# A change to a kernel

A Trainium2 kernel in raw Bass. Each change is traced through the code before it is run; then its result is given, and at the end why.

## The inputs

From the reference program:

~~~python
D_MODEL = 1024
BATCH = 1
SEQ = 512
DEPTH = 1
DEC_BATCH = 8
DEC_SEQ = 16
PAST_LEN = 512
CHUNK = 64
D_CONV = 1024
CONV_W = 3
N_RET_HEADS = 4
RET_DK = 256
RET_DV = 512
D_RET_QK = N_RET_HEADS * RET_DK
D_RET_V = N_RET_HEADS * RET_DV
D_FF = 2816
ROPE_BASE = 10000.0
LN_EPS = 1e-5
GN_EPS = 1e-6
ALPHA = (2 * DEPTH) ** 0.25
BETA = (8 * DEPTH) ** -0.25
SPLITS = (D_CONV, D_CONV, D_CONV, D_RET_QK, D_RET_QK, D_RET_V, D_RET_V, D_MODEL, D_MODEL)
D_IN = sum(SPLITS)
kernel_name = "hybrid_shortconv_retention_macaron_deepnorm_step"
_drawn_inputs = setup_inputs
def setup_inputs(seed: int = 0) -> dict:
    key = jax.random.key(seed)
    ks = jax.random.split(key, 24)
    f32 = jnp.float32
    def nrm(k, shape, scale):
        return jax.random.normal(k, shape, f32) * scale
    def gain(k):
        return 1.0 + nrm(k, (DEPTH, D_MODEL), 0.02)
    def bias(k):
        return nrm(k, (DEPTH, D_MODEL), 0.02)
    col_scale = jnp.concatenate([
        jnp.full((n,), BETA if i in (2, 5) else 1.0, f32) for i, n in enumerate(SPLITS)])
    return {
        "x_prompt": nrm(ks[0], (BATCH, SEQ, D_MODEL), 1.0),
        "x_sample": nrm(ks[1], (DEC_BATCH, DEC_SEQ, D_MODEL), 1.0),
        "cache_conv": nrm(ks[2], (DEPTH, DEC_BATCH, CONV_W - 1, D_CONV), 1.0),
        "state_ret": nrm(ks[3], (DEPTH, DEC_BATCH, N_RET_HEADS, RET_DK, RET_DV), 1.0),
        "ln1_g": gain(ks[4]),
        "ln1_b": bias(ks[5]),
        "ffn1_w_up": nrm(ks[6], (DEPTH, D_MODEL, 2 * D_FF), D_MODEL ** -0.5),
        "ffn1_w_down": nrm(ks[7], (DEPTH, D_FF, D_MODEL), BETA * D_FF ** -0.5),
        "w_in": nrm(ks[8], (DEPTH, D_MODEL, D_IN), D_MODEL ** -0.5) * col_scale,
        "conv_w": nrm(ks[9], (DEPTH, CONV_W, D_CONV), CONV_W ** -0.5),
        "w_conv_br": nrm(ks[10], (DEPTH, D_CONV, D_MODEL), BETA * D_CONV ** -0.5),
        "w_ret_br": nrm(ks[11], (DEPTH, D_RET_V, D_MODEL), BETA * D_RET_V ** -0.5),
        "w_out": nrm(ks[12], (DEPTH, D_MODEL, D_MODEL), BETA * D_MODEL ** -0.5),
        "ln2_g": gain(ks[13]),
        "ln2_b": bias(ks[14]),
        "ffn2_w_up": nrm(ks[15], (DEPTH, D_MODEL, 2 * D_FF), D_MODEL ** -0.5),
        "ffn2_w_down": nrm(ks[16], (DEPTH, D_FF, D_MODEL), BETA * D_FF ** -0.5),
        "ln3_g": gain(ks[17]),
        "ln3_b": bias(ks[18]),
    }
def setup_inputs(seed=0):
    import zlib
    import numpy as np
    out = dict(_drawn_inputs(seed))
    spreads = {}
    factors = {'ln2_g': 2.717, 'ln2_b': 2.836, 'ln3_g': 2.875, 'ln3_b': 2.903}
    for name, (base, spread) in spreads.items():
        noise = np.random.default_rng([zlib.crc32(name.encode()), seed]).standard_normal(out[name].shape)
        drawn = base * np.exp(spread * noise) if base else spread * noise
        out[name] = __import__('jax').numpy.asarray(drawn.astype(out[name].dtype))
    for name, factor in factors.items():
        out[name] = (out[name] * factor).astype(out[name].dtype)
    return out
~~~

## The kernel

This version passes the check below. Parts that the changes do not touch are left out, as marked.

~~~python
from contextlib import ExitStack
import concourse.bass as bass
import numpy as np
from concourse import mybir
D = 1024
NP, NS_, TS = 512, 8, 16
NT = NP + NS_ * TS
TT = NT // 128
PT = NP // 128
HALF = NT // 2
KT = D // 128
D_FF = 2816
FT = D_FF // 128
PAIRS = 10
GROUPS = (2, 4, 4, 4, 4, 4)
H, DK, DV = 4, 256, 512
PAST_LEN = 512
ALPHA = 2.0 ** 0.25
LN_EPS, GN_EPS = 1e-5, 1e-6
ROPE_BASE = 10000.0
EARLY = 3
FIRST_UNITS = 4
FIRST_HI = 4
IDLE_START = 24
LEVEL = 512
ADDED = 2
LEAD = 1
X_PIECES = [(half, range(k, k + 2)) for half in range(2) for k in range(0, KT, 2)]
NSPL = 3
FFN_CHUNKS = 4 + FT
QUADS = 2 * PAIRS
NQRAW = 2
HEAD_CHUNKS = 9
SWISH_TILES = 3
GATE_UNITS = 6
CHUNKS = 2 * FFN_CHUNKS + GATE_UNITS + KT + H * HEAD_CHUNKS + KT
HEAD_BANKS = 62
SECOND, LAST = FFN_CHUNKS, CHUNKS - FFN_CHUNKS
# ... lines 39 to 45 stand in the diff
            [c for c in range(SECOND, LAST - OUT_PARTS)] + [LAST - OUT_PARTS + n for n in OUT_LATE] +
            [c for c in range(LAST, CHUNKS)])
RELEASES = release_order()
def released(c):
    return RELEASES.index(c) + 1
def slots():
    holds, out = [None] * NSPL, []
    for c in range(CHUNKS):
        if c in EXTRA_SLOT:
            out.append(EXTRA_SLOT[c])
            continue
        r = min(range(NSPL), key=lambda n: -1 if holds[n] is None else released(holds[n]))
        holds[r] = c
        out.append(r)
    return out
SLOTS = slots()
def slot_of(c):
    return SLOTS[c]
def used_before(c):
    earlier = [e for e in range(c) if SLOTS[e] == SLOTS[c]]
    return released(earlier[-1]) if earlier else 0
# ... lines 67 to 73 stand in the diff
    return sum(SLOTS[e] == SLOTS[c] and e not in BY_ACT for e in range(FIRST_HI, c + 1))
PROJECTIONS = [(what, j) for j, more in enumerate((("s0", "s1", "gc1"), ("s2", "s3", "gr1"), ("s4", "gc2", "gr2"),
                                                 ("s5", "gc3")))
               for what in ("cc", "ch", "q", "k") + more + ("cb",)]
QUAD_COUNT = (QUADS, len(PROJECTIONS), QUADS)
QUAD_START = (0, QUADS, QUADS + len(PROJECTIONS))
QUAD_GROUP = (4, len(PROJECTIONS), 4)
PROJ = QUAD_START[1]
PROJ_BANKS = 2 * 4 + 3 * QUADS + 2 * TT * len(GROUPS) + 2 * TT + 2 * 4
HEADS_BANKS = PROJ_BANKS + 3 * len(PROJECTIONS) + 1 + 2 * 2 + 2 * KT
def stage_of(n):
    return sum(n >= at for at in QUAD_START[1:])
def local(n):
    return n - QUAD_START[stage_of(n)]
def ffn_index(n):
    return n if n < QUADS else n - len(PROJECTIONS)
def banks_of(n):
    return 4 if n == QUAD_START[2] - 1 else 3
def is_gate(q):
    return PROJECTIONS[q][0][0] == "g"
def is_swish(q):
    return PROJECTIONS[q][0][0] == "s"
def swishes(q):
    return sum(is_swish(p) for p in range(q))
def swish_tiles(n):
    return [(n, 0), (n, 1)] if n < H else [(2 * (n - H) + m, 2) for m in range(2)]
def is_spilled(q):
    return PROJECTIONS[q][0] in ("q", "k") or is_gate(q) or is_swish(q)
def spills(q, parity):
    return sum(is_spilled(p) for p in range(parity, q, 2))
def gates_made(q):
    return 4 + sum(is_gate(p) for p in range(q + 1))
GATES = gates_made(len(PROJECTIONS) - 1) + 2
HT_S, HT_M, HT_Q, HT_K, HT_G, HT_W = 0, 512, 640, 768, 773, 776
class Count:
    def __init__(self, at=0):
        self.at = at
    def __call__(self, more=0):
        return self.at + more
    def past(self, n):
        return self.at >= n
    def add(self, k=1):
        self.at += k
A11, S12, A12, S3, A22, S4 = range(6)
SLOT = {A11: 0, S12: 1, A12: 3, S3: 4, A22: 5, S4: 6}
def operand_order(stage):
    order = [(0, what) for what in range(6)]
    quads, group = QUAD_COUNT[stage], QUAD_GROUP[stage]
    for q in range(quads):
        starts, ends = q % group == 0, q % group == group - 1
        if starts and q + 1 < quads:
# ... lines 125 to 132 left out
PLACE = [{item: n for n, item in enumerate(operand_order(stage))} for stage in range(3)]
P1, P6, P7, P4 = range(4)
def chain_order(stage):
    order = []
    quads, group = QUAD_COUNT[stage], QUAD_GROUP[stage]
# ... lines 138 to 146 left out
LINK = [{item: n for n, item in enumerate(chain_order(stage))} for stage in range(3)]
# ... lines 148 to 153 left out
def chained(n, product):
    stage = stage_of(n)
    return 4 * QUAD_START[stage] + LINK[stage][local(n), product] + 1
def operand(n, what):
    stage = stage_of(n)
    return 6 * QUAD_START[stage] + PLACE[stage][local(n), what] + 1
T_HIGH_ORDER = (0, 2, 1, 3)
T_LOW_ORDER = [(0, 1, 2, 3) if stage == 1 else (0, 2, 1, 3) for stage in range(3)]
def lows_of_x(stage, t):
    return 4 * stage + T_LOW_ORDER[stage].index(t) + 1
# ... lines 164 to 177 left out
def build_layer(nc, a):
# ... lines 179 to 181 left out
    with ctx:
# ... lines 183 to 193 left out
        raw = sb("raw", [128, NSPL, D])
        wl = nc.alloc_sbuf_tensor_at("wl", [128, NSPL, D], f32r, offset=raw_at)
        wh = sb("wh", [128, NSPL, D], f32r)
        ident = sb("ident", [128, 128])
        mv = sb("mv", [128, TT + 1, 2])
# ... lines 199 to 223 left out
        sig, h32 = fz.take("sig", [128, NT]), fz.take("h32", [128, NT])
# ... lines 225 to 233 left out
        hh = fm.take("hh", [128, max(GROUPS), NT], f32r)
        hl = fm.take("hl", [128, max(GROUPS), NT], f32r)
# ... lines 236 to 295 left out
        def w_raw(s):
            return raw[:, s, :] if s < NSPL else raw_x[s - NSPL][:, :]
        def w_hi(s):
            return wh[:, s, :] if s < NSPL else wh_x[s - NSPL][:, :]
        def w_lo(s):
            return wl[:, s, :] if s < NSPL else wl_x[s - NSPL][:, :]
        ps = ctx.enter_context(nc.psum_tensor("ps", [128, 8, 512], f32))
        raw_loaded = [sem(f"raw_loaded{i}") for i in range(NSPL + 2)]
        hi_loaded = [sem(f"hi_loaded{i}") for i in range(NSPL + 2)]
# ... lines 305 to 314 left out
        t_summed, t_hi, t_ready = sem("t_summed"), sem("t_hi"), sem("t_ready")
        chunk_used = sem("chunk_used")
# ... lines 317 to 329 left out
        act_done = sem("act_done")
        x_ready = sem("x_ready")
        h_ready = sem("h_ready")
        plain_summed = sem("plain_summed")
# ... lines 334 to 391 left out
        def slot_free(engine, c):
            if c == CHUNKS - 1:
# ... lines 394 to 398 left out
            elif used_before(c):
                engine.wait_ge(chunk_used, used_before(c))
        @block.sync
        def _(sync):
# ... lines 403 to 410 left out
            def load_quad(stage):
                n = qk.at
                if n == QUAD_START[stage] + QUAD_COUNT[stage] + (NQRAW if stage == 0 else 0):
# ... lines 414 to 463 left out
            def projections():
                load(4)
                fourth = SECOND + FIRST_UNITS - 1
# ... lines 467 to 525 left out
            assert (ck.at, qk.at) == (CHUNKS, sum(QUAD_COUNT))
        @block.gpsimd
        def _(pool):
            ck, hk, qk = Count(FIRST_HI), Count(FIRST_HI), Count()
            def high(n):
                while hk.at < min(n, CHUNKS):
                    c = hk.at
                    r = slot_of(c)
                    if c not in BY_ACT:
                        slot_free(pool, c)
                        pool.dma_start(w_hi(r), a["weights"][c]).then_inc(hi_loaded[r], 16)
                    hk.add()
            def low():
                c = ck.at
                high(c + 1)
                r = slot_of(c)
                pool.wait_ge(raw_loaded[r], 16 * loads_of_slot(c))
                if c in BY_ACT:
                    pool.wait_ge(hi_made, BY_ACT.index(c) + 1)
                else:
                    pool.wait_ge(hi_loaded[r], 16 * high_loads_of_slot(c))
                pool.tensor_tensor(w_lo(r), w_raw(r), w_hi(r).bitcast(f32), ALU.subtract).then_inc(chunk_split, 1)
                ck.add()
            def sums(stage):
                n = qk.at
                if n == QUAD_START[stage] + QUAD_COUNT[stage]:
                    return
                c0, c1 = 2 * (n % NQRAW), 2 * (n % NQRAW) + 1
                for c in (c0, c1):
                    pool.wait_ge(quad_loaded[c], 16 * (n // NQRAW + 1))
                if n:
                    pool.wait_ge(quad_ready, operand(n - 1, S12))
                pool.tensor_tensor(qs[:, 0, :], qraw[:, c0, 512:1024], qraw[:, c1, 512:1024],
                                   ALU.add).then_inc(pool_sums, 1)
                if n:
                    pool.wait_ge(quad_ready, operand(n - 1, S3))
                pool.tensor_tensor(qs[:, 2, :], qraw[:, c0, 0:512], qraw[:, c0, 512:1024],
                                   ALU.add).then_inc(pool_sums, 1)
                qk.add()
            def all_sums(stage):
                n = qk.at
                sums(stage)
                pool.wait_ge(pool_sums, 2 * n + 1)
                pool.tensor_tensor(qs[:, 1, :], qs[:, 0, :], quad_source(n, A11), ALU.add).then_inc(later_sums, 1)
                pool.wait_ge(later_sums, 2 * n + 1)
                pool.wait_ge(quad_ready, operand(n - 1, S4))
                pool.tensor_tensor(qs[:, 3, :], qs[:, 1, :], quad_source(n, A12), ALU.add).then_inc(later_sums, 1)
            def ffn(k):
                if k == 0:
                    sums(0)
                else:
                    high(ck(4))
                    pool.wait_ge(z_ready, TT + EARLY)
                    low()
                    low()
                    low()
                    pool.wait_ge(z_ready, 2 * TT)
# ... lines 583 to 590 stand in the diff
                    high(ck(3))
                    for part in range(3):
                        sums(2 * k)
                        if (g, part) == (len(GROUPS) - 1, 2):
                            pool.wait_ge(c22_made, QUAD_START[2 * k] + QUADS - 1)
                        low()
                    if (k, g) == (0, len(GROUPS) - 1):
                        all_sums(1)
                    else:
                        sums(2 * k)
                    if g == len(GROUPS) - 1:
                        high(ck(1))
                        pool.wait_ge(h_summed, PAIRS * (k + 1))
                    low()
            def projections():
                high(ck(4))
                pool.wait_ge(z_ready, EARLY)
                low()
                low()
                low()
                pool.wait_ge(z_ready, TT)
                low()
                pool.wait_ge(t_ready, 4 * 1 + 4)
                sums(1)
                for _ in range(3):
                    sums(1)
                    low()
                for _ in range(len(PROJECTIONS) - 5):
                    sums(1)
            ffn(0)
            projections()
            for _ in range(KT - 1 + H * HEAD_CHUNKS + KT - 1):
                high(ck(2))
                low()
            low()
            all_sums(2)
            ffn(1)
            pool.wait_ge(y_biased, 16)
            for t in range(ADDED):
                pool.wait_ge(y_scaled, t + 1)
                pool.dma_start(y_rows(t), y[:, t, :], accum_op=ALU.add).then_inc(y_added, 16)
        @block.tensor
        def _(pe):
            ck, bk, hr, zr, hd, kc = (Count() for _ in range(6))
            owed = [False]
            def mm(out, lhs, rhs, start, stop, adds=False):
                ins = nc.tensor.matmul(out, lhs, rhs, start=start, stop=stop, skip_group_check=adds)
                if owed[0]:
                    owed[0] = False
                    ins.then_inc(chunk_used, 1)
                return ins
# ... lines 642 to 712 left out
            def out_products():
# ... lines 714 to 740 left out
                assert len(parts) == OUT_PARTS
# ... lines 742 to 747 left out
            def last_products(b0, bank_of, freed):
                done = {(t, 0): 2 for t in range(LEAD)}
                def product(s, half, k, t):
# ... lines 751 to 754 left out
                    last = mm3(ps[:, (b0 + bank_of(t, half)) % 8, :], (hh[:, k, tok], hl[:, k, tok]),
# ... lines 756 to 759 left out
            def last_down(led, h0):
# ... lines 761 to 765 left out
                for n, (half, k0) in enumerate(((1, 0), (0, 2), (1, 2))):
                    parts.append((chunk(), half, k0))
                    if n:
                        pe.wait_ge(h_ready, h0 + 4)
# ... lines 770 to 779 left out
            def final_down(led, h0):
# ... lines 781 to 788 left out
                pe.wait_ge(h_ready, h0 + 4)
# ... lines 790 to 801 left out
            def first_down():
                slots, b0 = [], bk.at
                def product(n, t, k):
                    tok = slice(t * 128, (t + 1) * 128)
                    last = mm3(ps[:, (b0 + n * TT + t) % 8, :], (hh[:, k, tok], hl[:, k, tok]),
# ... lines 807 to 810 left out
                for k in range(2):
                    pe.wait_ge(h_ready, hr(k + 1))
# ... lines 813 to 825 left out
            def lead_down():
                pe.wait_ge(h_ready, hr(2))
                s = chunk()
                for t in range(LEAD):
                    b, tok = bank(), slice(t * 128, (t + 1) * 128)
                    for kk in range(2):
                        mm3(ps[:, b, :], (hh[:, kk, tok], hl[:, kk, tok]),
# ... lines 833 to 850 left out
            def quad(n):
# ... lines 852 to 855 left out
                def sums_of_x(t):
                    if local(n) == 0:
                        pe.wait_ge(t_ready, lows_of_x(stage_of(n), t))
# ... lines 859 to 890 left out
            def ffn(first):
# ... lines 892 to 896 left out
                for u in range(FIRST_UNITS if first else 0):
                    unit_of_chunk(x_wait=x_piece if u == 0 else None)
                n = 0 if first else QUAD_START[2]
                for g, tiles in enumerate(GROUPS):
# ... lines 901 to 908 left out
                    elif g < len(GROUPS) - 1:
                        for half in range(2):
                            natural(tiles // 2, hh, hl, lambda k: pe.wait_ge(h_ready, h0 + k + 1),
# ... lines 912 to 915 left out
            def to_T(pieces):
                for t, q in pieces:
# ... lines 918 to 924 left out
                    for k in range(4):
                        last = nc.tensor.transpose(cols(k, 128, ps[:, transposed_bank(b, t, q), :]),
                                                   cols(4 * q + k, 128, z[:, t, :]), ident[:, :])
                        if owed[0]:
                            owed[0] = False
                            last.then_inc(chunk_used, 1)
# ... lines 931 to 935 left out
            def first_units():
# ... lines 937 to 943 left out
                def late_tiles():
# ... lines 945 to 947 left out
                    bk.add(2 * FIRST_UNITS)
# ... lines 949 to 969 left out
                for u in range(1, FIRST_UNITS - 1):
# ... lines 971 to 979 left out
                u, s = FIRST_UNITS - 1, slot_of(ck.at)
# ... lines 981 to 990 left out
                for u in range(FIRST_UNITS):
# ... lines 992 to 1000 left out
            def transposed(srcs, done=True):
                b = bank()
                for k, src in enumerate(srcs):
                    last = nc.tensor.transpose(cols(k, 128, ps[:, b, :]), src, ident[:, :])
                    if owed[0]:
                        owed[0] = False
                        last.then_inc(chunk_used, 1)
# ... lines 1008 to 1117 left out
            assert ck.at == CHUNKS
        @block.scalar
        def _(act):
            bk, root, ad, sn, hi, kept = (Count() for _ in range(6))
            roles, merged = {}, {}
            def result(ins):
                ad.add()
                ins.then_inc(act_done, 1)
            def copy(out, in_, **kw):
                return nc.scalar.activation(out, in_, ACT.Copy, **kw)
            def full(n=1):
                b = bk.at % 8
                bk.add(n)
                act.wait_ge(psum_full, bk())
                return b
            def ln_load(k):
                act.dma_start(lng[:, :], a[f"ln{k}_g"].to_broadcast([128, D])).then_inc(ln_in, 16)
                act.dma_start(lnb[:, :], a[f"ln{k}_b"].to_broadcast([128, D])).then_inc(ln_in, 16)
            def quad_hi_part(n, what):
                act.wait_ge(quad_loaded[2 * (n % NQRAW) + (what != A11)], 16 * (n // NQRAW + 1))
                if what == S12:
                    act.wait_ge(later_sums, 2 * n + 1)
                if what == S3:
                    act.wait_ge(pool_sums, 2 * n + 2)
                if what == S4:
                    act.wait_ge(later_sums, 2 * n + 2)
                hi.add()
                assert hi.at == operand(n, what)
                copy(quad_slot(wqh, what), quad_source(n, what)).then_inc(quad_hi, 1)
            def chain_copy(n, product, out, **kw):
                act.wait_ge(chain_full, chained(n, product))
                copy(out, ps[:, roles[n][0], 0:HALF], **kw).then_inc(chain_copied, 1)
            def first_copy(n):
                chain_copy(n, P1, pu[:, n % 2, 0, :])
            def plain_hi(n):
                act.wait_ge(plain_summed, n + 1)
                result(copy(hh[:, n % 2, :], h32[:, :]))
            def x_hi_parts(stage, js=range(4)):
                for j in js:
                    t = T_HIGH_ORDER[j]
                    act.wait_ge(t_summed, 4 * stage + j + 1)
                    copy(th[:, t, :], t32[:, t, :]).then_inc(t_hi, 1)
            def window(ffn):
                if ffn == 0:
                    x_hi_parts(0)
                    first_hi_part(3)
                n = QUAD_START[2 * ffn]
                b = full(2)
                result(nc.scalar.activation(two(sig[:, :]), pair(b), ACT.Sigmoid))
                bk.add(2)
                if ffn == 0:
                    quad_hi_part(n, A11)
# ... lines 1170 to 1178 stand in the diff
                act.wait_ge(psum_free, bk())
                b = full(2)
                result(nc.scalar.activation(two(sig[:, :]), pair(b), ACT.Sigmoid))
# ... lines 1182 to 1187 stand in the diff
                    act.dma_start(ident[:, :], a["ident"]).then_inc(consts_in, 16)
                    act.dma_start(odd_even[:, :], a["odd_even"]).then_inc(consts_in, 16)
                    act.dma_start(convw[:, :, :], a["conv_w"]).then_inc(cache_in, 16)
                    act.dma_start(cache[:, :, :, :], a["cache"]).then_inc(cache_in, 16)
            def gate(n):
                if stage_of(n) == 1:
                    if is_gate(local(n)):
                        c = result_tile(local(n))
                        act.wait_ge(psum_free, merged[n])
                        nc.scalar.activation(c[:, :, :], c[:, :, :], ACT.Sigmoid).then_inc(gate_made, 1)
                    elif is_swish(local(n)):
                        act.wait_ge(psum_free, merged[n])
                        if swishes(local(n)):
                            act.wait_ge(swish_made, swishes(local(n)))
                        nc.scalar.activation(swish_sig, tiles_of(result_tile(local(n))),
                                             ACT.Sigmoid).then_inc(swish_sig_made, 1)
                    return
                m = ffn_index(n)
                c = quad_tile(m % 2)
                if m % 2 == 0:
                    act.wait_ge(psum_free, merged[n])
                    act.wait_ge(h_ready, 2 * (m // QUADS + 1) + 2 * (m // 2))
                    nc.scalar.activation(quad_tile(1), c, ACT.Sigmoid).then_inc(sig_made, 1)
                else:
                    at = 2 * (m // 2 % 2)
                    act.wait_ge(h_summed, m // 2 + 1)
                    copy(by_tile(hh[:, at:at + 2, :]), c).then_inc(h_hi, 1)
            def quad(n):
                c = result_tile(local(n)) if stage_of(n) == 1 else quad_tile(ffn_index(n) % 2)
                prepares, starts, ends = not ends_stage_at(n, 1), starts_group(n), ends_group(n)
                if starts:
                    roles[n] = bank_roles(bk.at % 8)
                    first_copy(n)
                    quad_hi_part(n + 1, A11)
                chain_copy(n, P6, pu[:, n % 2, 1, :])
                if not starts:
                    gate(n - 1)
                if prepares:
                    quad_hi_part(n + 1, S12)
                    act.wait_ge(y_full, n + 1)
                    quad_hi_part(n + 1, A12)
                chain_copy(n, P7, pu[:, n % 2, 2, :], scale=-1.0)
                if prepares:
                    quad_hi_part(n + 1, S3)
                if not ends:
                    roles[n + 1] = bank_roles((bk.at + 3) % 8)
                    first_copy(n + 1)
                    if not ends_stage_at(n, 2):
                        quad_hi_part(n + 2, A11)
                act.wait_ge(c22_made, n + 1)
# ... lines 1238 to 1293 left out
            def first_hi_part(c, part=slice(0, D)):
                if (c, part.stop) == (0, D // 2):
                    act.wait_ge(first_half_loaded, 16)
                else:
                    act.wait_ge(raw_loaded[c % NSPL], 16 * (c // NSPL + 1))
                copy(wh[:, c % NSPL, part], raw[:, c % NSPL, part]).then_inc(first_hi, 1)
# ... lines 1300 to 1328 left out
            def projections():
                x_hi_parts(1)
# ... lines 1331 to 1373 left out
            def chunk_hi_part(c):
                r = slot_of(c)
                act.wait_ge(raw_loaded[r], 16 * loads_of_slot(c))
                copy(w_hi(r), w_raw(r)).then_inc(hi_made, 1)
            def head(i):
# ... lines 1379 to 1385 left out
                chunk_hi_part(VALUES_BY_ACT[i])
# ... lines 1387 to 1454 left out
            chunk_hi_part(OUT_BY_ACT[0])
            chunk_hi_part(OUT_BY_ACT[1])
# ... lines 1457 to 1459 left out
            chunk_hi_part(OUT_BY_ACT[2])
# ... lines 1461 to 1466 left out
            def square(t):
# ... lines 1468 to 1470 left out
                result(nc.scalar.activation(squares[:, 3 * (t % 2), :], z[:, t, :], ACT.Square, bias=mv[:, t, 0:1],
                                            accum_out=mv[:, t, 1:2]))
# ... lines 1473 to 1491 left out
            act.wait_ge(conv_out, 16)
            act.wait_ge(sp_out, 16 * H)
            for slot in range(4):
                act.wait_ge(state_out[slot], 32 * H)
        @block.vector
        def _(dve):
            bk, ad, st, hr, zr, root, lo, xc = (Count() for _ in range(8))
            V = nc.vector
            def step(ins):
                st.add()
                ins.then_inc(dve_step, 1)
            def after():
                dve.wait_ge(dve_step, st())
            def full(n=1):
                b = bk.at % 8
                bk.add(n)
                dve.wait_ge(psum_full, bk())
                return b
            def act_result(n=1):
                ad.add(n)
                dve.wait_ge(act_done, ad())
            def tt(out, x, y, op):
                return V.tensor_tensor(out, x, y, op)
            def split(hi, lo, x):
                step(V.tensor_copy(hi, x))
                after()
                return tt(lo, x, hi.bitcast(f32), ALU.subtract)
            def quad_lo_part(n, what):
                lo.add()
                assert lo.at == operand(n, what)
                dve.wait_ge(quad_hi, lo())
                tt(quad_slot(wql, what), quad_source(n, what), quad_slot(wqh, what).bitcast(f32),
                   ALU.subtract).then_inc(quad_ready, 1)
            def second_sum(n):
                dve.wait_ge(pool_sums, 2 * n + 1)
                if n:
                    dve.wait_ge(quad_ready, operand(n - 1, S12))
                tt(qs[:, 1, :], qs[:, 0, :], quad_source(n, A11), ALU.add).then_inc(later_sums, 1)
            def fourth_sum(n):
                dve.wait_ge(later_sums, 2 * n + 1)
                if n:
                    dve.wait_ge(quad_ready, operand(n - 1, S4))
                tt(qs[:, 3, :], qs[:, 1, :], quad_source(n, A12), ALU.add).then_inc(later_sums, 1)
            def x_sum(stage, n):
                def quarter(k, half):
                    return (xin[:, k:k + 4, half * HALF:(half + 1) * HALF] if stage else x_first[:, half, k:k + 4, :])
                b11, b12, b21, b22 = (quarter(k, half) for k in (0, 4) for half in range(2))
                n1, n2, t3, t4 = (four(t32[:, j, :]) for j in range(4))
                t0 = 4 * stage
                if n == 0:
                    dve.wait_ge(psum_free, bk())
# ... lines 1543 to 1549 stand in the diff
                    ins = V.scalar_tensor_tensor(out=n2, in0=n1, scalar=-1.0, in1=b22, op0=ALU.mult, op1=ALU.subtract)
                if n == 3:
                    dve.wait_ge(t_summed, t0 + 3)
                    ins = V.scalar_tensor_tensor(out=t4, in0=n2, scalar=-1.0, in1=b21, op0=ALU.mult, op1=ALU.subtract)
                ins.then_inc(t_summed, 1)
            def x_sums(stage):
                for n in range(4):
                    x_sum(stage, n)
            def x_lo_parts(stage, js=range(4)):
                dve.wait_ge(t_summed, 4 * stage + 4)
                for t in T_LOW_ORDER[stage][js[0]:js[-1] + 1]:
                    dve.wait_ge(t_hi, 4 * stage + T_HIGH_ORDER.index(t) + 1)
                    tt(tl[:, t, :], t32[:, t, :], th[:, t, :].bitcast(f32), ALU.subtract).then_inc(t_ready, 1)
            def plain_tile(u, sums_inside=False):
                act_result()
                b = full(2)
                s = two(sig[:, :])
                tt(s, pair(b), s, ALU.mult).then_inc(psum_free, 2)
                dve.wait_ge(psum_free, bk())
# ... lines 1569 to 1584 stand in the diff
                h = hh[:, at:at + 2, :]
                dve.wait_ge(h_hi, m // 2 + 1)
                tt(by_tile(hl[:, at:at + 2, :]), quad_tile(1), by_tile(h.bitcast(f32)),
                   ALU.subtract).then_inc(h_ready, 2)
            def tile(v, m):
                return tiles_of(v)[:, m, :]
            def conv_weight(n, c):
                return convw[:, n, c:c + 1]
            def conv_prompt(j, m):
                u, y, c = tile(ccbuf, m), tile(cy, m), 2 * j + m
                after()
                dve.wait_ge(conv_made, j)
                step(V.tensor_scalar(y[:, 0:NP], u[:, 0:NP], conv_weight(2, c), None, ALU.mult))
                for n in (1, 0):
                    late = 2 - n
                    after()
                    step(V.scalar_tensor_tensor(out=y[:, late:NP], in0=u[:, 0:NP - late], scalar=conv_weight(n, c),
                                                in1=y[:, late:NP], op0=ALU.mult, op1=ALU.add))
            def conv_sample(j):
                def seqs(v, m):
                    return tile(v, m)[:, NP:NT].rearrange("p (s r) -> p s r", s=NS_)
                parts = [(seqs(ccbuf, m), seqs(cy, m), cache[:, 2 * j + m, :, :], 2 * j + m) for m in range(2)]
                after()
                for u, y, old, c in parts:
                    step(V.tensor_scalar(y, u, conv_weight(2, c), None, ALU.mult))
                for n in (1, 0):
                    late = 2 - n
                    after()
                    for u, y, old, c in parts:
                        step(V.scalar_tensor_tensor(out=y[:, :, late:TS], in0=u[:, :, 0:TS - late],
                                                    scalar=conv_weight(n, c), in1=y[:, :, late:TS],
                                                    op0=ALU.mult, op1=ALU.add))
                for n in (1, 0):
                    after()
                    for u, y, old, c in parts:
                        step(V.scalar_tensor_tensor(out=y[:, :, 0:2 - n], in0=old[:, :, n:2], scalar=conv_weight(n, c),
                                                    in1=y[:, :, 0:2 - n], op0=ALU.mult, op1=ALU.add))
                for m, (u, y, old, c) in enumerate(parts):
                    step(V.tensor_copy(cout[:, c, 0:1, :],
                                       tile(ccbuf, m)[:, NP - 2:NP].rearrange("p (o r) -> p o r", o=1)))
                    step(V.tensor_copy(cout[:, c, 1:1 + NS_, :], u[:, :, TS - 2:TS]))
            def after_projection(q):
                what, j = PROJECTIONS[q]
                c = result_tile(q)
                dve.wait_ge(psum_free, bk())
                if what == "ch":
                    step(tt(ccbuf[:, :, :], ccbuf[:, :, :], c[:, :, :], ALU.mult))
                if what in ("q", "k"):
                    conv_prompt(j, "qk".index(what))
                if is_swish(q):
                    dve.wait_ge(swish_sig_made, swishes(q + 1))
# ... lines 1636 to 1643 left out
            def quad(n):
# ... lines 1645 to 1668 left out
                tt(c[:, 3, :], pu[:, n % 2, 2, :], ps[:, w, 0:HALF], ALU.subtract).then_inc(c22_made, 1)
# ... lines 1670 to 1689 left out
            def banks_freed(n):
                bk.add(n)
                V.memset(mv[:, TT, 0:1], 0.0).then_inc(psum_free, n)
            def rotate(raw_tile):
# ... lines 1694 to 1699 left out
                step(tt(rot[:, 0, :], rope[:, 0, :], rot[:, 0, :], ALU.subtract))
                step(tt(rot[:, 1, :], rope[:, 1, :], rot[:, 1, :], ALU.add))
                after()
            def rotate_query(i):
                dve.wait_ge(qk_in, 32 * (i + 1))
                rotate(q_raw)
            def query(i):
                step(split(qh[:, :, :], ql[:, :, :], rot[:, :, :]))
                dve.wait_ge(table_in, i * 16 + 16)
                for d in range(2):
                    step(tt(qx[:, d, 0:128], rot[:, d, NP:NT], ht[:, HT_Q:HT_Q + 128], ALU.mult))
            def projections():
                n = PROJ
                x_sums(1)
                x_lo_parts(1)
                dve.wait_ge(gate_made, 2)
                banks_freed(4)
                quad_lo_part(n, A22)
                quad_lo_part(n, S4)
                second_sum(n + 1)
                fourth_sum(n + 1)
                dve.wait_ge(gate_made, 4)
                banks_freed(4)
                dve.wait_ge(cache_in, 32)
                for q in range(len(PROJECTIONS)):
                    quad(n + q)
                after_projection(len(PROJECTIONS) - 1)
                for k in range(KT):
                    dve.wait_ge(conv_hi, k + 1)
                    tt(zl[:, k, :], yr[:, k, :], zh[:, k, :].bitcast(f32), ALU.subtract).then_inc(conv_ready, 1)
                dve.wait_ge(gate_made, GATES)
                banks_freed(4)
                for m in range(KT):
                    if m % 2 == 0:
                        dve.wait_ge(gate_c_in[m // 2], 16)
                    b = full(2)
                    tt(two(yr[:, m, :]), pair(b), two(yr[:, m, :]), ALU.mult).then_inc(psum_free, 2)
                    if m == KT - 3:
                        step(V.memset(qx[:, :, 128:144], 0.0))
                        step(V.memset(sc[:, 1408:1424], 0.0))
                        dve.wait_ge(rope_in, 32)
                        rotate_query(0)
                        query(0)
            def ffn(k):
                n = QUAD_START[2 * k]
                if k == 0:
                    x_sums(0)
                    second_sum(n)
                    fourth_sum(n)
                    first_low_part(3, 5)
                    plain_tile(0)
                    x_lo_parts(0, range(2))
# ... lines 1752 to 1760 stand in the diff
                quad_lo_part(n, A11)
                quad_lo_part(n, S12)
                down(0.5 / ALPHA, 0, range(2, TT))
                quad_lo_part(n, A12)
                quad_lo_part(n, S3)
                down(0.5 / ALPHA, 1, range(TT - 2))
                quad_lo_part(n, A22)
                quad_lo_part(n, S4)
                down(0.5 / ALPHA, 1, range(TT - 2, TT))
                second_sum(n + 1)
                fourth_sum(n + 1)
                for g in range(1, len(GROUPS)):
                    for q in range(4):
                        quad(n)
                        n += 1
                    if g < len(GROUPS) - 1:
                        down(0.5 / ALPHA, 0)
                        down(0.5 / ALPHA, 1)
            def down(scale, half, tiles=range(TT), residual=z):
                for t in tiles:
                    b = full()
                    zt = cols(half, 512, z[:, t, :])
                    V.scalar_tensor_tensor(out=zt, in0=ps[:, b, :], scalar=scale, in1=cols(half, 512, residual[:, t, :]),
                                           op0=ALU.mult, op1=ALU.add).then_inc(psum_free, 1)
                dve.wait_ge(psum_free, bk())
            def ask_root(c0, c1, eps, per=None):
                var = mv[:, c0:c1, 1]
                root.add()
                if per is None:
                    V.tensor_scalar(rt[:, 0, c0:c1], var, eps, None, ALU.add).then_inc(root_asked, 1)
                else:
                    V.tensor_scalar(rt[:, 0, c0:c1], var, per, eps, ALU.mult, ALU.add).then_inc(root_asked, 1)
            def inv_root(c0, c1, eps, per=None):
                ask_root(c0, c1, eps, per)
                inv_of_root(c0, c1)
            def inv_of_root(c0, c1):
                r, inv, t = rt[:, 1, c0:c1], rt[:, 2, c0:c1], rt[:, 3, c0:c1]
                act_result()
                step(V.reciprocal(inv, r))
                after()
                step(tt(t, inv, inv, ALU.mult))
                after()
                step(tt(t, t, rt[:, 0, c0:c1], ALU.mult))
                after()
                step(V.tensor_scalar(t, t, -0.5, 1.5, ALU.mult, ALU.add))
                after()
                step(tt(inv, inv, t, ALU.mult))
                after()
            def moments(half, tiles):
                for t in tiles:
                    step(V.bn_stats(stats[:, t, 6 * half:6 * half + 6], cols(half, 512, z[:, t, :])))
            def inv_deviation(tiles):
                after()
                for t in tiles:
                    step(V.bn_aggr(mv[:, t, :], stats[:, t, :]))
                after()
                inv_root(tiles[0], tiles[-1] + 1, LN_EPS / ALPHA ** 2)
            def scale_and_shift(tiles, parts=((slice(0, D), z_ready),)):
                for t in tiles:
                    for c, ready in parts:
                        step(V.scalar_tensor_tensor(out=z[:, t, c], in0=z[:, t, c], scalar=mv[:, t, 0:1],
                                                    in1=lng[:, c], op0=ALU.subtract, op1=ALU.mult))
# ... lines 1823 to 1864 left out
            def last_norm(scale):
# ... lines 1866 to 1872 left out
                def mean(t):
                    dve.wait_ge(psum_free, bk())
                    V.tensor_scalar(mv[:, t, 0:1], stats[:, t, 0:1], stats[:, t, 1:2], -1.0 / D,
                                    ALU.add, ALU.mult).then_inc(mean_made, 1)
                def with_gain(t):
                    dve.wait_ge(mean_made, t + 1)
                    step(V.scalar_tensor_tensor(out=y[:, t, :], in0=z[:, t, :], scalar=mv[:, t, 0:1],
                                                in1=lng[:, :], op0=ALU.add, op1=ALU.mult))
                def inv_deviation_of(tiles):
                    act_result(len(tiles))
# ... lines 1883 to 1905 left out
            def transposed_freed(k, tiles):
                dve.wait_ge(x_low, 2 * TT * (k - 1) + 2 * (tiles[-1] + 1))
                dve.wait_ge(x_kept, 2 * TT * (k - 1) + 2 * (tiles[-1] + 1))
                V.memset(mv[:, TT, 0:1], 0.0).then_inc(psum_free, 2 * len(tiles))
            def to_T(pieces):
                early = pieces is EARLY_PIECES
                at = bk.at
                for t, q in LOW_ORDER if early else pieces:
# ... lines 1914 to 1919 left out
                    tt(xl[:, part[0], part[1]], ps[:, b, :].rearrange("p (a b) -> p a b", a=4),
                       xh[:, part[0], part[1]].bitcast(f32), ALU.subtract).then_inc(x_low, 1)
# ... lines 1922 to 1924 left out
            def first_low_part(c, made, part=slice(0, D)):
                dve.wait_ge(first_hi, made)
                tt(wl[:, c % NSPL, part], raw[:, c % NSPL, part], wh[:, c % NSPL, part].bitcast(f32),
                   ALU.subtract).then_inc(first_low, 1)
            V.memset(ones[:, :].bitcast(f32), 1.0).then_inc(ones_made, 1)
            for n, (half, ks) in enumerate(X_PIECES):
                c, f = slice(half * HALF, (half + 1) * HALF), slice(ks[0], ks[-1] + 1)
                act_result()
                tt(xl[:, f, c], x_first[:, half, f, :], xh[:, f, c].bitcast(f32), ALU.subtract).then_inc(x_ready, 1)
# ... lines 1934 to 1943 left out
            def normalise(b, c, out):
                V.tensor_scalar(out, ps[:, b, :], mv[:, c, 0:1], rt[:, 2, c:c + 1],
                                ALU.subtract, ALU.mult).then_inc(psum_free, 1)
# ... lines 1947 to 1959 left out
            def gated_lo(n):
                act_result()
                hi, lo, tmp, _ = gated_parts(n)
                step(tt(lo, tmp, hi.bitcast(f32), ALU.subtract))
            def head(i):
# ... lines 1965 to 1969 left out
                for t in range(TT):
                    b = full()
                    act_result(1 if t < PT else 2)
                    hi, lo = (vh[:, t, :], vl[:, t, :]) if t < PT else (v4[0][:, :], v4[1][:, :])
                    tt(lo, ps[:, b, :], hi.bitcast(f32), ALU.subtract).then_inc(psum_free, 1)
# ... lines 1975 to 1978 left out
                def scores_split(c0, c1):
                    step(V.tensor_copy(sch[:, c0:c1], sc[:, c0:c1]))
                    after()
                    return tt(scl[:, c0:c1], sc[:, c0:c1], sch[:, c0:c1].bitcast(f32), ALU.subtract)
# ... lines 1983 to 1986 left out
                act_result(TT)
                V.memset(mv[:, TT, 0:1], 0.0).then_inc(psum_free, TT)
# ... lines 1989 to 2010 left out
                for c in range(5):
                    step(V.bn_aggr(mv[:, c, :], stats[:, c, 0:6]))
# ... lines 2013 to 2016 left out
                for half in range(2):
                    act_result()
# ... lines 2019 to 2035 left out
                step(V.bn_aggr(mv[:, 5, :], stats[:, 5, 0:6]))
# ... lines 2037 to 2077 left out
                def merge_lo(m):
                    dve.wait_ge(merged_hi, m + 1)
                    tt(xl[:, m, :], yr[:, m, :], xh[:, m, :].bitcast(f32), ALU.subtract).then_inc(merged_ready, 1)
# ... lines 2081 to 2240 left out
~~~

## The check

Each version is built for the chip and then run in the instruction-level simulator with its race detector on. The run must end, and the outputs must be finite and agree with the reference within bounds. A version can fail by a data race, a semaphore race, a deadlock, NaN or inf, wrong values, a read of memory that it has not written, or a refusal by the build. The simulator fills memory that was never written with NaN and refuses most reads of bytes that still belong to an earlier tile.

## Change 1, to the kernel above

~~~diff
--- before.py
+++ after.py
@@ -39,7 +39,7 @@
 DOWN_PARTS, OUT_PARTS = 4, KT // 2 + 1
 DOWN_LATE, OUT_LATE = (3, 0, 2, 1), (1, 0, 3, 4, 2)
 EXTRA_SLOT = {SECOND - 1: NSPL, SECOND: NSPL,
-              LAST - OUT_PARTS + 1: NSPL, LAST - OUT_PARTS + 2: NSPL + 1, LAST + 1: NSPL, CHUNKS - 1: NSPL}
+              LAST - OUT_PARTS + 1: NSPL, LAST - OUT_PARTS + 2: NSPL + 1, LAST + 2: NSPL, CHUNKS - 1: NSPL}
 FIRST_IN_DEAD = (SECOND - 1, LAST - OUT_PARTS + 1, LAST - OUT_PARTS + 2)
 def release_order():
     return ([c for c in range(SECOND - DOWN_PARTS)] + [SECOND - DOWN_PARTS + n for n in DOWN_LATE] +
@@ -67,7 +67,8 @@
 HEADS = SECOND + GATE_UNITS + KT
 VALUES_BY_ACT = [HEADS + HEAD_CHUNKS * i + 3 for i in range(H)]
 OUT_BY_ACT = list(range(LAST - OUT_PARTS + 2, LAST))
-BY_ACT = VALUES_BY_ACT + OUT_BY_ACT
+DOWN_BY_ACT = [LAST + FIRST_UNITS, LAST + FIRST_UNITS + 1]
+BY_ACT = VALUES_BY_ACT + OUT_BY_ACT + DOWN_BY_ACT
 def loads_of_slot(c):
     return sum(SLOTS[e] == SLOTS[c] for e in range(c + 1))
 def high_loads_of_slot(c):
@@ -583,8 +584,6 @@
                     low()
                 high(ck(2))
                 low()
-                if k == 1:
-                    pool.wait_ge(t_ready, 4 * 2 + 1)
                 low()
                 sums(2 * k)
                 for g in range(1, len(GROUPS)):
@@ -1170,9 +1169,10 @@
                     quad_hi_part(n, S12)
                 else:
                     x_hi_parts(2, range(1))
+                    chunk_hi_part(DOWN_BY_ACT[0])
                 plain_hi(2 * ffn)
                 if ffn:
-                    x_hi_parts(2, range(1, 4))
+                    x_hi_parts(2, range(1, 3))
                 if ffn == 0:
                     for what in (A12, S3, A22, S4):
                         quad_hi_part(n, what)
@@ -1182,6 +1182,9 @@
                 if ffn == 0:
                     act.dma_start(z[:, 0:PT, :], a["x_prompt"].rearrange("(t p) d -> p t d", p=128)).then_inc(z_in, 16)
                     act.dma_start(z[:, PT, :], a["x_sample"]).then_inc(z_in, 16)
+                else:
+                    x_hi_parts(2, range(3, 4))
+                    chunk_hi_part(DOWN_BY_ACT[1])
                 plain_hi(2 * ffn + 1)
                 bk.add(2 + 2 * TT)
                 if ffn == 0:
@@ -1543,7 +1546,7 @@
                     ins = tt(n1, b11, b12, ALU.subtract)
                 if n == 1:
                     if stage:
-                        dve.wait_ge(chunk_used, released((SECOND, LAST + 1)[stage - 1]))
+                        dve.wait_ge(chunk_used, released((SECOND, LAST + 2)[stage - 1]))
                     ins = tt(t3, b22, b12, ALU.subtract)
                 if n == 2:
                     dve.wait_ge(t_summed, t0 + 1)
@@ -1569,16 +1572,15 @@
                 b = full(2)
                 tt(two(h32[:, :]), pair(b), s, ALU.mult).then_inc(psum_free, 2)
                 dve.wait_ge(psum_free, bk())
+                V.memset(mv[:, TT, 0:1], 0.0).then_inc(plain_summed, 1)
                 if sums_inside:
                     x_sum(2, 1)
-                    dve.wait_ge(t_summed, 4 * 2 + 2)
-                V.memset(mv[:, TT, 0:1], 0.0).then_inc(plain_summed, 1)
+                act_result()
+                tt(hl[:, u, :], h32[:, :], hh[:, u, :].bitcast(f32), ALU.subtract).then_inc(h_ready, 1)
                 if sums_inside:
                     x_sum(2, 2)
                     x_sum(2, 3)
                     dve.wait_ge(t_summed, 4 * 2 + 4)
-                act_result()
-                tt(hl[:, u, :], h32[:, :], hh[:, u, :].bitcast(f32), ALU.subtract).then_inc(h_ready, 1)
             def h_lo_part(n):
                 m = ffn_index(n)
                 at = 2 * (m // 2 % 2)
@@ -1752,9 +1754,8 @@
                 else:
                     x_sum(2, 0)
                     plain_tile(0, sums_inside=True)
-                    x_lo_parts(2, range(1))
                 plain_tile(1)
-                x_lo_parts(2 * k, range(2 - k, 4))
+                x_lo_parts(2 * k, range(2 - 2 * k, 4))
                 hr.add(2)
                 dve.wait_ge(z_in, 32)
                 down(0.5 / ALPHA, 0, range(2))
~~~

### Trace

1. Hunks in order.
 - `EXTRA_SLOT`: key `LAST + 1` (85) becomes `LAST + 2` (86) for slot 3. Touches `SLOTS`, `used_before`, load counts.
 - `BY_ACT` gains `DOWN_BY_ACT` = 88, 89 (LAST = 84). Touches `hi_made`, `hi_loaded`, `wh`.
 - Pool `ffn(1)`: the wait `t_ready` >= 9 before the second `low()` goes.
 - ACT `window(1)`: `chunk_hi_part(88)` after the first x high part; parts 1, 2 after `plain_hi(2)`; part 3 and `chunk_hi_part(89)` after the second Sigmoid.
 - `x_sum` n == 1: waits for release of 86, not 85.
 - `plain_tile`: `plain_summed` before `x_sum(2, 1)`, `h_ready` before sums 2 and 3, and a `t_summed` >= 10 wait dropped.
 - `ffn` on DVE: one `x_lo_parts(2, range(0, 4))` after `plain_tile(1)`.

2. Slots by hand. FFN_CHUNKS = 26, CHUNKS = 110, SECOND = 26, LAST = 84. Release order is 0..21, 25, 22, 24, 23, 26..78, 80, 79, 82, 83, 81, 84..109. From 27 the slots run 1, 0, 2 repeating, so 77 is in 2, 78 in 1, 79 in 0; 80 and 81 take 3 and 4; 82 takes 2, 83 takes 1. Then 84 takes 0 (after 79), 85 takes 2 (after 82), 86 is slot 3 (after 80), 87 takes 1 (after 83), 88 takes 0 (after 84), 89 takes 2 (after 85), 90 takes 1. Formerly 85 was in 3 and 86 in 2; from 87 on the slot numbers are unchanged. Chunks 84..87 still occupy four distinct slots at once.

3. Can the loads of 84..87 block? `slot_free` thresholds are `chunk_used` 81, 82, 80, 83. All come from out-projection chunks, which PE uses before 84, so none depends on a later load. Chunks 88 and 89 need 85 and 86, the releases of 84 and 85. A release rides on the next matmul through `owed`, and matmuls complete in order.

4. `hi_made` numbering. `BY_ACT` is 43, 52, 61, 70, 81, 82, 83, 88, 89, so Pool's `low` waits `BY_ACT.index(c) + 1` = 8 and 9. ACT increments in the same order: four heads, three `OUT_BY_ACT`, then the two in `window(1)`. `chunk_hi_part` is bound in the ACT body by the time `window(1)` calls it. Pool's `high` skips both chunks, and `high_loads_of_slot` excludes the same set, so the count for 91 or 92 stays equal to the DMAs issued.

5. Is `wh` slot 0 free when ACT writes it for 88? `chunk_hi_part` waits `raw_loaded[r]` at `16 * loads_of_slot(c)`; that load follows `chunk_used` >= 85, after PE's last read of 84. Pool's in-place subtraction reads `w_raw` and `w_hi` after `hi_made`, which also follows ACT's read of raw. Later DMA high parts (91 into slot 0, 92 into slot 2) pass `slot_free`. Ordered both ways, and the operands are the forms already used for 81 to 83.

6. Does the pool lose protection with the `t_ready` wait gone? The next `low()` handles 89 under `raw_loaded[2]` and `hi_made` 9. `sums(2)` waits `quad_loaded` and `quad_ready` of the previous quad. Neither touches `tl`. The removed wait would now be a trap, since `tl[0]` is made only after `plain_tile(1)`, whose last result is behind ACT's copy of 89; that copy does not need Pool. Nothing remaining needs the edge.

7. ACT and DVE round trip. DVE: `x_sum(2, 0)` gives `t_summed` 9, then Sigmoid result 1, the two products, `plain_summed` 3. ACT: Sigmoid, `th[0]` at 9, copy of 88, `plain_hi(2)` at `plain_summed` 3, then parts at 10 and 11. DVE: `x_sum(2, 1)` after `chunk_used` 87, `act_result` for `plain_hi(2)`, low part, sums 2 and 3 to 12. ACT's parts at 10 and 11 come after `plain_hi(2)`, so DVE's `act_result` does not wait on them. ACT then waits `psum_free`, makes the second Sigmoid, part 3 at 12, copy of 89, `plain_hi(3)`. DVE's four `act_result` calls match four `result` calls; `t_hi` and `hi_made` do not count in `act_done`. No cycle here.

8. Does PE reach the release of 86 without DVE passing `x_sum(2, 1)`? It needs the first matmul after 86, in unit 87. Both `psum_free` increments of `plain_tile(0)` precede this wait, so its four banks are already freed. `low()` for 87 precedes anything waiting on 88. The lines 949 to 1000 are left out, so the exact bank waits are unseen; no printed edge closes a loop.

9. Sync's order between loads of 88, 89 and the quads is left out. Could a third stage-2 quad load stand ahead of 89? If it reuses `qraw` after the first quad, it needs `quad_lo_part(n, A22)`, which DVE makes after `down(0.5 / ALPHA, 1, range(TT - 2))`; that half already required the later down chunk in the earlier version. So 89 had to come first there, and the sync code is untouched.

10. Memory shared with slot 3. The `x_sum` wait at n == 1 indicates that `t32` reuses this slot; it now names 86, the chunk that sits there. Released index: 84 + 3 = 87. t3, n2 and t4 all follow that wait on DVE. New exposure: `h32` and `hh[:, 0]` are written while 86 may still be live. `hh` cannot lie in slot 3, since chunk 25 sits there while the last group's four `hh` tiles are multiplied. For `h32`, the old order wrote `t32[2]` between its write and ACT's read, and all sums before the low part read it, so `h32` is disjoint from `t32`. The placement of `raw_x` and `wh_x` is left out, and that remainder stays open.

11. Is `h32` complete at the earlier `plain_summed`? The line before is `dve.wait_ge(psum_free, bk())`, covering the product that wrote it. ACT's copy finishes before `act_result`; the low part then reads `h32` and `hh`. `plain_tile(1)` rewrites `h32` on DVE only after these. `sig` is rewritten by ACT only after `psum_free` from both readers.

12. Dropped `t_summed` >= 10 wait: n2 still waits 9 for n1, t4 waits 11 for n2. `x_lo_parts` waits 12, then each `t_hi` at 9, 10, 11, 12 in the order 0, 2, 1, 3, which is ACT's order. `range(2 - 2 * k, 4)` is 2..3 for k = 0 and 0..3 for k = 1: every low part once, `t_ready` ending at 12. The late `th[3]` write falls while `sig` is live; earlier `sig` was overwritten while `th[3]` was live, so they are disjoint.

13. Weighing. The counts, slots and round trips all agree, and no printed line gives a certain failure. The riskiest new access is slot 3 holding 86 while tile 0 is finished; `dve.wait_ge(chunk_used, released((SECOND, LAST + 2)[stage - 1]))` orders its overwriting. Remaining risk lies in the unseen placement of the extra slot and the sync order. The forecast is a pass.

Verdict before the run: it passes the check (chance of passing: 82 in 100).

### Result

The version failed with a data race.

~~~text
RaceCondition: Single-core race (core 0)
READ(xin_64) without proper synchronization with prior op WRITE(hh_62) which is Activation instruction #968, but this READ is only synchronized with Activation instructions through #965.
Prior Instruction I-16100 : ACT Activation wait:S[plain_summed]>=3 out=[dt.float32r@hh_62_set:[[2560, 128], [1, 640]]] in=[dt.float32@h32_53_set:[[640, 128], [1, 640]], 0, 1, 0] func=ActivationFunctionType.Copy  update:S[act_done]++1
Current Instruction I-19685 : DVE TensorTensor wait:S[chunk_used]>=87 out=[dt.float32@t32_60_set+2560:[[5120, 128], [1, 1280]]] in=[dt.float32@xin_64_set+2880:[[5120, 128], [640, 4], [1, 320]], dt.float32@xin_64_set+320:[[5120, 128], [640, 4], [1, 320]]] op=AluOpType.subtract  update:S[t_summed]++1
~~~

## Trying a fix

The message pairs ACT instruction #968, which writes `hh[:, 0, :]` after `plain_summed` >= 3, with the DVE read that makes t3 in `x_sum(2, 1)`. So `hh` shares memory with `xin`. Change 1 put the `plain_summed` memset before `x_sum(2, 1)` and dropped its `t_summed` >= 10 wait, so ACT may overwrite b12 (element 320 onward) before t3 reads it. The old order still read b22 and b21 after `plain_summed`, so tile 0 of `hh` falls in the first half of `xin`. `hl` is taken next to `hh`; each has 4 * 640 elements against 8 * 640 in `xin`, so `hl[:, 0, :]` likely falls on b21 and b22. The same slip is writing it before sums 2 and 3. This repair supplies both read-before-overwrite orders: 10 before `plain_summed`, 12 before `hl`.

~~~diff
--- before.py
+++ after.py
@@ -1573,13 +1573,14 @@
                 tt(two(h32[:, :]), pair(b), s, ALU.mult).then_inc(psum_free, 2)
                 dve.wait_ge(psum_free, bk())
-                V.memset(mv[:, TT, 0:1], 0.0).then_inc(plain_summed, 1)
                 if sums_inside:
                     x_sum(2, 1)
-                act_result()
-                tt(hl[:, u, :], h32[:, :], hh[:, u, :].bitcast(f32), ALU.subtract).then_inc(h_ready, 1)
+                    dve.wait_ge(t_summed, 4 * 2 + 2)
+                V.memset(mv[:, TT, 0:1], 0.0).then_inc(plain_summed, 1)
                 if sums_inside:
                     x_sum(2, 2)
                     x_sum(2, 3)
                     dve.wait_ge(t_summed, 4 * 2 + 4)
+                act_result()
+                tt(hl[:, u, :], h32[:, :], hh[:, u, :].bitcast(f32), ALU.subtract).then_inc(h_ready, 1)
             def h_lo_part(n):
                 m = ffn_index(n)
~~~

ACT's `hh` write now follows both reads of the first half, and the `hl` write follows all four sums. ACT's parts at `t_summed` 10 and 11 are made before DVE waits for `plain_hi(2)`, so that exchange closes no cycle. The new risk is that `plain_summed` 3 stands behind `chunk_used` 87, which PE must reach without tile 0 of `hh`; its four banks are freed first. The left-out placement of slot 3 and the sync order remain open, but a pass is likely. Chance of passing: 82 in 100.

The patched version passed the check.

The run confirms that restoring the printed order removes the race and that no deadlock or wrong value follows; the patched version was not run on a chip. The patch cures the fault. It gives up the early `plain_summed` and `h_ready` inside `plain_tile`, but keeps the slot move and ACT's copies of 88 and 89. That `hl[:, 0, :]` lies on `b21` and `b22` is a guess at left-out layout; no run tested that half alone. One sentence of the try needs correcting: ACT makes its high parts at `t_summed` 10 and 11 after `plain_hi(2)`. What DVE issues before it waits for `plain_hi(2)` are the sums that raise `t_summed` to 12, and none of them waits for those high parts.

## Why change 1 failed

A signal that lets another engine overwrite shared bytes has to follow the completion of every read of their old contents that no other wait orders before the overwrite. Before the change, `x_sum(2, 1)` and `dve.wait_ge(t_summed, 4 * 2 + 2)` both stood ahead of `plain_summed`, which gave that order for `hh`. A chip could be harmed too: the Trainium skill's architecture page has engines synchronise only through semaphores, so `t3` could take in new `hh` values (not run).

The trace in hindsight. The forecast of a pass was wrong. Step 12 let the dropped `t_summed` >= 10 wait go because n2 and t4 have waits of their own. It asked only what later sums need, not what the wait published. As neither the memset nor the next sum needs it, its place before `plain_summed` pointed to a read that had to finish before ACT's write.

Step 10 tested the early `hh[:, 0]` write against slot 3 and never against the sums' source `xin`. Step 11 checked `h32` and `sig` but not the destination's older readers. Step 7 showed that no cycle arises, which says nothing about overwriting.

Step 6 also calls the removed Pool wait "a trap", yet its next clause, that ACT's copy of 89 does not need Pool, takes away the ground for that claim. Step 13 ranked the wrong access as riskiest.

To carry over. When a completion wait before a cross-engine signal is dropped or moved after it, ask which reads it let the signal vouch for, and check the signalled engine's destination against the sources of every read whose completion the signal no longer follows.
